# A change to a kernel

A Trainium2 kernel in raw Bass. Each change is traced through the code before it is run; then its result is given, and at the end why.

## The inputs

From the reference program:

~~~python
D_MODEL = 1024
BATCH = 1
SEQ = 512
DEPTH = 1
CHUNK = 64
N_MEM = 256
MIX_WIDTH = D_MODEL
M_WIDTH = MIX_WIDTH // 2
M_HEADS = 4
M_HDIM = M_WIDTH // M_HEADS
M_CONV = 4
F_BIAS_LO = 3.0
F_BIAS_HI = 6.0
R_WIDTH = MIX_WIDTH - M_WIDTH
R_HDIM = 64
R_HEADS = R_WIDTH // R_HDIM
R_DECAY_LORA = 64
R_AAA_LORA = 64
R_GATE_LORA = 160
DECAY_SCALE = math.exp(-0.5)
X_HEADS = 4
X_HDIM = D_MODEL // X_HEADS
D_FF = 2816
FFN_CONV = 3
NORM_EPS = 1e-6
GN_EPS = 64e-5
M_COLS = 4 * M_WIDTH + 2 * M_HEADS
R_COLS = 3 * R_WIDTH + R_DECAY_LORA + R_AAA_LORA + R_GATE_LORA
IN_COLS = M_COLS + R_COLS
MEM_LEN = 256
ROPE_THETA = 500000.0
EPS = 1e-6
NEG = -1e30
Q_BLOCK = 128
N_BRANCH = 3
BRANCH_WIDTH = 512
A_HEADS = 8
A_HEAD_DIM = 64
A_ROT = A_HEAD_DIM // 4
IDX_HEADS = 8
IDX_DIM = 64
IDX_ROT = IDX_DIM // 4
TOPK_MAX = 256
B_HEADS = 8
B_NOPE = 64
B_ROPE = 32
B_VDIM = 64
B_QK = B_NOPE + B_ROPE
B_Q_RANK = 384
B_KV_RANK = 256
M_HEAD_DIM = 128
_drawn_inputs = setup_inputs
def setup_inputs(seed=0):
    out = dict(first_inputs(seed))
    for name, value in second_inputs(seed + 1).items():
        if name != "x":
            out[name + "_2"] = value
    return out
def setup_inputs(seed=0):
    import zlib
    import numpy as np
    out = dict(_drawn_inputs(seed))
    spreads = {}
    factors = {'norm_mix': 2.811,
     'm_conv_b': 7.819,
     'm_norm_g': 6.73,
     'r_a0': 3.293,
     'r_kk': 8.0,
     'r_gn_g': 7.506,
     'r_gn_b': 6.72,
     'norm_x': 8.0,
     'norm_mem': 8.0,
     'norm_ffn': 3.866,
     'f_conv_b': 5.644,
     'norm_final': 2.756,
     'g_norm_2': 7.951,
     'g_qn_a_2': 8.0,
     'g_kn_a_2': 8.0,
     'g_cq_2': 8.0,
     'g_ckv_2': 8.0,
     'g_qn_b_2': 8.0,
     'g_kn_b_2': 8.0,
     'g_mem_2': 8.0,
     'g_qn_m_2': 8.0,
     'g_kn_m_2': 8.0}
    for name, (base, spread) in spreads.items():
        noise = np.random.default_rng([zlib.crc32(name.encode()), seed]).standard_normal(out[name].shape)
        drawn = base * np.exp(spread * noise) if base else spread * noise
        out[name] = __import__('jax').numpy.asarray(drawn.astype(out[name].dtype))
    for name, factor in factors.items():
        out[name] = (out[name] * factor).astype(out[name].dtype)
    return out
~~~

## The kernel

This version passes the check below. Parts that the changes do not touch are left out, as marked.

~~~python
import math
from collections import namedtuple
from contextlib import ExitStack, contextmanager
import numpy as np
import concourse.bass as bass
from concourse import mybir
F32 = mybir.dt.float32
F32R = mybir.dt.float32r
I32 = mybir.dt.int32
ALU = mybir.AluOpType
ACT = mybir.ActivationFunctionType
AX = mybir.AxisListType.X
P = 128
S = 512
D = 1024
DT = D // P
# ... lines 17 to 20 left out
NEG = -1e30
# ... lines 22 to 31 left out
XH, XHD = 4, 256
# ... lines 33 to 36 left out
AH, AHD, AROT = 8, 64, 16
# ... lines 38 to 52 left out
def padded(blocks, before=0):
# ... lines 54 to 96 left out
            plan.append(("branch", feature_tile("w_branch_2", m * P, P, BW, n * BW)))
# ... lines 98 to 213 left out
    def ge(self, n):
        return self.sem, self.base + n
    def all(self):
        return self.sem, self.base + self.total
class Kernel:
# ... lines 219 to 233 stand in the diff
    def sbuf(self, ctx, name, shape, dt=F32, high=False, streamed=False):
        size = -(-math.prod(shape[1:]) * 4 // 32) * 32
        phase = self.placed["parts"] if streamed else 0
        step = ROW if streamed else 32
        def begin(hole):
            return hole[1] - size - (hole[1] - size - phase) % step if high else hole[0] + (phase - hole[0]) % step
        fits = [(i, hole) for i, hole in enumerate(self.holes) if hole[0] <= begin(hole) <= hole[1] - size]
        i, hole = fits[-1 if high else 0]
        start = begin(hole)
        self.holes[i:i + 1] = [rest for rest in ((hole[0], start), (start + size, hole[1])) if rest[0] < rest[1]]
        ctx.callback(self.release, start, start + size)
        self.placed[name] = start
        return self.nc.alloc_sbuf_tensor_at(name, shape, dt, offset=start)
    def over(self, name, shape, dt, other, offset=0):
        return self.nc.alloc_sbuf_tensor_at(name, shape, dt, offset=self.placed[other] + offset)
    def release(self, start, end):
        holes = []
        for hole in sorted(self.holes + [(start, end)]):
# ... lines 252 to 333 left out
def feature_major(x, ktiles=DT, n=S):
    def emit(k, pe, t0, bank, arriving=None):
        for kt in range(ktiles):
            t = t0 + kt // 8
            if kt % 8 == 0:
                pe.wait_ge(*k.tile_ready(t))
            if arriving:
                pe.wait_ge(*arriving.ready(kt))
            hi, lo = k.slot(t)
            cols = slice((kt % 8) * P, (kt % 8 + 1) * P)
            last = product(k, bank[:, 0:n], Halves(hi[:, cols], lo[:, cols]), x[:, kt, 0:n], kt == 0, kt == ktiles - 1)
            if kt % 8 == 7 or kt == ktiles - 1:
                last.then_inc(k.tile_used, 1)
    return emit
# ... lines 348 to 354 stand in the diff
        count[job.engine] += 1
# ... lines 356 to 362 stand in the diff
                before(sp)
            k.prefetch(sp, k.used)
            if after:
                after(sp)
        @block.tensor
        def _(pe):
            if arriving:
                arriving.pe(pe)
            for i, (job, (t0, t1)) in enumerate(zip(jobs, slots)):
                assert all(k.plan[t][0] == job.name for t in range(t0, t1))
                if beside and i == beside_at[1]:
                    pe.wait_ge(*taken[jobs[beside.nt - 1].engine].ge(nth[beside.nt - 1]))
                    beside.pe_sums(pe)
                if beside and i == beside_at[2]:
                    if i > 4:
                        pe.wait_ge(*taken[jobs[4].engine].ge(nth[4]))
                    beside.pe_turns(pe)
                if i == 1 and arriving:
# ... lines 381 to 386 stand in the diff
            for i, (job, (t0, t1)) in enumerate(zip(jobs, slots)):
                if name == "act":
                    if beside and i in beside_at:
                        (beside.act_squares, beside.act_roots, beside.act_parts)[beside_at.index(i)](eng)
                    k.split_high(eng, t1 + LEAD)
                if job.engine == name:
                    eng.wait_ge(k.tile_used, t1)
                    job.take(eng, chain, k.banks[i % banks]).then_inc(*taken[name].inc())
                for j in ([i - 1] if i else []) + ([i] if i == len(jobs) - 1 else []):
                    if name == "act" and jobs[j].then:
                        eng.wait_ge(*taken[jobs[j].engine].ge(nth[j]))
                        jobs[j].then(eng)
        @block.scalar
        def _(act):
            if arriving:
# ... lines 402 to 408 left out
        def _(dve):
# ... lines 410 to 412 left out
            if beside:
                beside.dve(dve)
        @block.gpsimd
        def _(pool):
            if arriving:
                if slots[0][0]:
                    k.split_low(pool, slots[0][0] + LEAD)
                arriving.pool(pool)
            if beside:
                k.split_low(pool, slots[beside_at[0]][0] + LEAD)
                beside.pool_squares(pool)
                k.split_low(pool, slots[beside_at[2]][0] + LEAD)
                beside.pool_parts(pool)
            k.split_low(pool, k.used + LEAD)
class Background:
# ... lines 428 to 434 stand in the diff
        return (i - self.alone) % 6 if i >= self.alone else 6 + i % 2
    def pe(self, pe, steps):
        k = self.k
        for at in range(self.pe_at, min(self.pe_at + steps, DT * len(self.jobs))):
            i, kt = divmod(at, DT)
            t = self.tile(i)
            if kt == 0:
                assert k.plan[t][0] == self.jobs[i][0]
                pe.wait_ge(*k.tile_ready(t))
# ... lines 444 to 449 stand in the diff
            self.pe_at = at + 1
            if kt == DT - 1:
                last.then_inc(k.tile_used, 1)
                k.used += 1
    def tile(self, i):
        return self.first + i + (self.hole[1] if i >= self.hole[0] else 0)
    def take(self, act, i):
        act.wait_ge(self.k.tile_used, self.tile(i) + 1)
        self.k.nc.scalar.copy(self.jobs[i][1], self.k.banks[self.bank(i)]).then_inc(self.k.background_taken, 1)
    def act(self, act, steps):
        for at in range(self.act_at, min(self.act_at + steps, DT * len(self.jobs))):
            i, kt = divmod(at, DT)
            if kt == 0:
                if i:
# ... lines 464 to 473 stand in the diff
            @block.scalar
            def _(act):
                self.act(act, max(0, gating.tiles * DT + 1 - self.act_at))
                act.wait_ge(k.background_taken, self.taken + gating.tiles)
                gating.act_gated(act)
                if tables:
                    self.act(act, DT)
                    tables.act(act)
# ... lines 482 to 484 left out
            def _(dve):
                gating.dve(dve)
                if tables:
                    tables.dve(dve)
# ... lines 489 to 496 left out
class Idle:
    def pe(self, pe, steps):
        pass
    def act(self, act, steps):
        pass
def project_tokens(k, name, x, tokens, take, ktiles=DT, width=512, before=None):
# ... lines 503 to 506 left out
    out_taken = k.counter("bank_taken_act")
# ... lines 508 to 534 left out
class Norms:
# ... lines 536 to 543 left out
        self.tiles = [(g, first, last) + tile for g, (size, members) in enumerate(groups)
                      for first, last, tile in [(m == 0, m == len(members) - 1, t) for m, t in enumerate(members)]]
# ... lines 546 to 569 left out
        self.tiles = [tile[:4] + (dst[:, i, :],) + tile[5:] for i, tile in enumerate(self.tiles)]
# ... lines 571 to 575 left out
    def all_ready(self, pe):
        for i in range(max(0, len(self.tiles) - 2), len(self.tiles)):
            pe.wait_ge(*self.ready(i))
    def act(self, act, beside=None):
# ... lines 580 to 584 left out
    def act_squares(self, act, beside=None, begin=0, end=MAX_ROWS):
        k, nc, G, n, nt, per, tiles = self.k, self.k.nc, self.named, self.n, self.nt, self.per, self.tiles
# ... lines 587 to 600 left out
        k, nc, G, n, nt, per, tiles = self.k, self.k.nc, self.named, self.n, self.nt, self.per, self.tiles
# ... lines 602 to 606 left out
        k, nc, G, n, nt, per, tiles = self.k, self.k.nc, self.named, self.n, self.nt, self.per, self.tiles
# ... lines 608 to 617 left out
        k, nc, G, n, nt, per, tiles = self.k, self.k.nc, self.named, self.n, self.nt, self.per, self.tiles
# ... lines 619 to 630 left out
        k, nc, G, n, nt, per, tiles = self.k, self.k.nc, self.named, self.n, self.nt, self.per, self.tiles
# ... lines 632 to 640 left out
        k, nc, G, n, nt, per, tiles = self.k, self.k.nc, self.named, self.n, self.nt, self.per, self.tiles
# ... lines 642 to 652 left out
        k, nc, G, n, nt, per, tiles = self.k, self.k.nc, self.named, self.n, self.nt, self.per, self.tiles
# ... lines 654 to 686 left out
        k, nc, G, n, nt, per, tiles = self.k, self.k.nc, self.named, self.n, self.nt, self.per, self.tiles
# ... lines 688 to 696 left out
    def dve(self, dve, beside=None):
# ... lines 698 to 703 left out
        k, nc, G, n, nt, per, tiles = self.k, self.k.nc, self.named, self.n, self.nt, self.per, self.tiles
# ... lines 705 to 721 left out
        k, nc, G, n, nt, per, tiles = self.k, self.k.nc, self.named, self.n, self.nt, self.per, self.tiles
# ... lines 723 to 746 left out
        k, nc, G, n, nt, per, tiles = self.k, self.k.nc, self.named, self.n, self.nt, self.per, self.tiles
# ... lines 748 to 806 left out
class Gating:
    def __init__(self, k, y, z, sg, dst, tiles):
        self.k, self.y, self.z, self.sg, self.dst, self.tiles = k, y, z, sg, dst, tiles
    def act_gated(self, act):
        G = self.k.counter
        for t in range(self.tiles):
            self.k.nc.scalar.activation(self.z[:, t, :], self.z[:, t, :], ACT.Silu).then_inc(*G("silu_ready").inc())
# ... lines 814 to 822 stand in the diff
            dve.wait_ge(*self.k.counter("silu_ready").ge(t + 1))
            self.k.nc.vector.tensor_tensor(self.z[:, t, :], self.y[:, t, :], self.z[:, t, :],
                                           ALU.mult).then_inc(*self.k.counter("gated_ready").inc())
        for t in range(self.tiles):
            dve.wait_ge(*self.k.counter("high_made").ge(t + 1))
            self.k.nc.vector.tensor_tensor(self.dst.lo[:, t, :], self.z[:, t, :], self.dst.hi[:, t, :].bitcast(F32),
                                           ALU.subtract).then_inc(*self.k.counter("low_made").inc())
class Splitting:
    def __init__(self, k, src, dst, tiles):
        self.k, self.src, self.dst, self.tiles = k, src, dst, tiles
    def ready(self, t):
        return self.k.counter("low_made").ge(t + 1)
    def all_ready(self, pe):
        pe.wait_ge(*self.ready(self.tiles - 1))
# ... lines 837 to 841 left out
    def dve(self, dve):
        for t in range(self.tiles):
            dve.wait_ge(*self.k.counter("high_made").ge(t + 1))
            self.k.nc.vector.tensor_tensor(self.dst.lo[:, t, :], self.src[:, t, :], self.dst.hi[:, t, :].bitcast(F32),
                                           ALU.subtract).then_inc(*self.k.counter("low_made").inc())
# ... lines 847 to 849 left out
    def __init__(self, name, x, bank, engine, take, n=S, ktiles=DT):
        self.name, self.x, self.engine, self.do_take, self.n, self.ktiles = name, x, engine, take, n, ktiles
        self.tiles, self.banks = -(-ktiles // 8), [bank]
# ... lines 853 to 861 left out
    def __init__(self, name, x, tokens, banks, dst, ktiles=DT, width=512):
        self.name, self.x, self.banks, self.dst, self.ktiles, self.width = name, x, banks, dst, ktiles, width
        self.engine, self.nt, self.per = "act", tokens // P, SLOT // width
        self.tiles = ktiles // self.per
# ... lines 866 to 877 left out
class Fill:
    def __init__(self, k, jobs, arriving=None, first=None, early=None):
        self.k, self.jobs, self.arriving, self.at_pe, self.at_act = k, jobs, early or arriving, 0, 0
# ... lines 881 to 888 left out
    def taken(self, j):
        return self.counters[self.jobs[j].engine].ge(sum(job.engine == self.jobs[j].engine for job in self.jobs[:j + 1]))
    def pe(self, pe, steps):
        k = self.k
        for j, i in self.plan[self.at_pe:self.at_pe + steps]:
            job = self.jobs[j]
            t, ends = self.first[j] + job.steps[i][0], job.steps[i][1]
            if i == 0:
                before = {self.jobs[b].engine: b for b in range(j) if set(self.jobs[b].banks) & set(job.banks)}
                for b in before.values():
                    pe.wait_ge(*self.taken(b))
# ... lines 900 to 903 left out
            if j == 0 and self.arriving:
                pe.wait_ge(*self.arriving.ready(i))
# ... lines 906 to 939 left out
        tiles = [k.x[:, i, :] for i in range(4)] + [q[:, i, :] for q in qk for i in range(2)] + [k.y[:, i, :] for i in (6, 7)]
# ... lines 941 to 991 left out
def mlstm(k, h_in, arriving, early, qk, v, o, rkv, wa, gd, lora, lora_g, pairs, rooms, core, raw, norm):
# ... lines 993 to 1012 left out
    jobs = []
    for i, name in enumerate(names):
        bank = FILLS[i % 2]
# ... lines 1016 to 1092 left out
    def norm_functions(act, h, step):
        if step == 0:
# ... lines 1095 to 1098 left out
            nc.scalar.activation(rs, k.banks[DEN], ACT.Square, scale=math.sqrt(EPS)).then_inc(*G("den_ready").inc())
# ... lines 1100 to 1119 left out
    def norm_end(dve, chain, h):
        chain(nc.vector.scalar_tensor_tensor(out=hm[:], in0=hm[:], scalar=k.vec("m_norm_g", h), in1=rs, op0=ALU.mult, op1=ALU.mult))
        dve.wait_ge(*fill.taken(names.index(f"o{h}")))
        nc.vector.tensor_tensor(y[:, h, :], hm[:], o[:, h, :], ALU.mult).then_inc(*normed.inc())
    def weigh(dve, chain, n):
        h, j = divmod(n, ST)
        ed = e[:, n % 4, 0:width[j]]
        dve.wait_ge(*expd.ge(n + 1))
        dve.wait_ge(*sent.ge(n + 1))
        chain(nc.vector.scalar_tensor_tensor(out=ed, in0=k.banks[SCORE[n % 2]][:, 0:width[j]], scalar=MHD ** -0.5, in1=ed,
                                             op0=ALU.mult, op1=ALU.mult))
        nc.vector.tensor_tensor(e[:, n % 4, 0:P], e[:, n % 4, 0:P], k.const("key_le_query"), ALU.mult).then_inc(*prob.inc())
# ... lines 1132 to 1140 left out
    with k.stage() as block:
# ... lines 1142 to 1155 left out
        def _(pe):
# ... lines 1157 to 1168 left out
            pe.wait_ge(*fill.taken(VALUES))
# ... lines 1170 to 1382 left out
def shifted(k, dve, chain, bank, dst, mu, tile, rows=P, at=0):
# ... lines 1384 to 1502 left out
        self.units = [b.rearrange("p (e u t) -> p e u t", e=2, u=ST) for b in k.banks]
# ... lines 1504 to 1516 left out
def rwkv_core(k, pairs, lanes, step_T, gain, gd, lora_g, rkv, norm):
# ... lines 1518 to 1581 left out
        for bank, left, right in ((lane.new, lane.invT, lane.tmp), (lane.newT, lane.tmp, lane.invT)):
# ... lines 1583 to 1653 left out
    def dve_masks(dve, g, nth, step):
# ... lines 1655 to 1657 left out
        if step < 2:
            dve.wait_ge(*C("product_ready").ge(3 * g + step + 1))
            for e in range(2):
                dst = (lane.lbk, lane.mbk)[step]
                nc.vector.tensor_tensor(dst[:, e], lane.units[lane.banks(g).products[step][e]],
                                        over(k.const(("before", "upto")[step]), 2, ST), ALU.mult).then_inc(*C("masked_ready").inc())
# ... lines 1664 to 1712 left out
        bank = k.banks[gate_bank[p]]
# ... lines 1714 to 1808 left out
def rwkv_outputs(k, ctx, state, step_T, gain, rkv, decay, norm):
    nc, G = k.nc, k.counter
    half = [slice(0, CH), slice(CH, P)]
    bank = [b[:, 0:PAIRS * CH].rearrange("p (q v) -> p q v", q=PAIRS) for b in k.banks]
# ... lines 1813 to 1832 left out
    with k.stage() as block:
        @block.sync
        def _(sp):
# ... lines 1836 to 1839 left out
            sp.wait_ge(k.small_landed, k.small)
# ... lines 1841 to 1866 left out
        def _(act):
# ... lines 1868 to 1872 left out
            for p in range(PAIRS):
                fill.act(act, 4)
                act.wait_ge(*G("sums_ready").ge(PAIRS + p + 1))
                nc.scalar.activation(square[p], k.banks[p], ACT.Sqrt, bias=k.vec("gn_eps"), scale=1.0 / RHD).then_inc(*G("root_ready").inc())
# ... lines 1877 to 1907 left out
def add_to_x(k, name, x, ktiles=DT, tiles=1, arriving=None, before=None, after=None):
    nc = k.nc
    project(k, [Job(name, feature_major(x, ktiles), "dve", lambda e, c, b, m=m: nc.vector.tensor_tensor(
        k.x[:, m, :], k.x[:, m, :], b, ALU.add), tiles) for m in range(DT)], arriving, before, after)
class Unit:
    def __init__(self, pairs, keys, value, width, out, row=0, mask=None, scale=None):
# ... lines 1914 to 1920 stand in the diff
    turned, copied, summed, taken = G("turned_ready"), G("turned_taken"), G("sum_ready"), G("out_taken")
    NS, NB = 4, 3
    TURN, SUM = 3, 4
    with ExitStack() as ctx:
# ... lines 1925 to 1933 stand in the diff
                        if i >= NB:
                            pe.wait_ge(*expd.ge(i - NB + 1))
# ... lines 1936 to 1939 left out
                        background.pe(pe, pace)
# ... lines 1941 to 1948 left out
                    if 0 <= i - SUM and (i - SUM) % ST == ST - 1:
                        m, h, un = i - SUM, (i - SUM) // ST, units[i - SUM]
                        pe.wait_ge(*copied.ge(m + 1))
                        if h:
                            pe.wait_ge(*taken.ge(h))
# ... lines 1954 to 1961 left out
            def _(dve):
                chain = Chain(dve, G("dve_step"))
                for i in range(n + 1):
                    if i < n:
# ... lines 1966 to 1977 left out
                        else:
                            chain(nc.vector.tensor_reduce(st[:, 0:1], src, AX, ALU.max))
                            nc.vector.tensor_scalar(st[:, 1:2], st[:, 0:1], -scale, None, ALU.mult).then_inc(*maxed.inc())
# ... lines 1981 to 1988 left out
            def _(act):
                for i in range(n + SUM):
                    if i < n:
# ... lines 1992 to 1996 left out
                        nc.scalar.activation(s[:, i % NS, 0:un.keys], src, ACT.Exp, bias=small[:, i % NS, 1:2],
                                             scale=1.0 if un.mask is not None else scale,
                                             accum_out=small[:, i % NS, 2:3]).then_inc(*expd.inc())
# ... lines 2000 to 2008 left out
                    if 0 <= i - SUM and (i - SUM) % ST == ST - 1:
# ... lines 2010 to 2012 left out
                        nc.scalar.copy(un.out, k.banks[5][rows, :] if len(un.value) == 1 else
                                       k.psum[:, 5:7, :]).then_inc(*taken.inc())
# ... lines 2015 to 2023 left out
def attend_pairs(k, units, values, outs, background):
# ... lines 2025 to 2027 left out
    turned, copied, summed, taken = G("turned_ready"), G("turned_taken"), G("sum_ready"), G("out_taken")
    NS, NB, STEPS = 2 * ST, 3, 2
    TURN, SUM, OUT = 3, 4, 5
    with ExitStack() as ctx:
        s = k.sbuf(ctx, k.fresh("scores"), [P, 2, P * ST * (ST + 1) // 2])
        pT = k.sbuf(ctx, k.fresh("probT"), [P, 2, ST, S])
        small = k.sbuf(ctx, k.fresh("row_stats"), [P, NS, 4])
# ... lines 2035 to 2039 left out
        with k.stage() as block:
            @block.tensor
            def _(pe):
                for j in range(n + SUM):
# ... lines 2044 to 2051 left out
                    if sums_pair(j):
                        p = (j - SUM) // ST
                        pe.wait_ge(*copied.ge(2 * (j - SUM) + 2))
                        if p:
                            pe.wait_ge(*taken.ge(p))
# ... lines 2057 to 2073 left out
            def _(dve):
                chain = Chain(dve, G("dve_step"))
                for j in range(n + 1):
                    if j < n:
                        un = units[j]
                        dve.wait_ge(*scored.ge(j + 1))
                        for e, (q, key, scale) in enumerate(un.heads):
# ... lines 2081 to 2083 left out
                            nc.vector.tensor_tensor_reduce(out=scores(j, e), in0=k.banks[u % NB][:, 0:un.keys], in1=un.mask,
                                                           scale=scale, scalar=-2 * NEG, op0=ALU.add, op1=ALU.min,
                                                           accum_out=small[:, u % NS, 1:2]).then_inc(*maxed.inc())
# ... lines 2087 to 2095 left out
            def _(act):
                for j in range(n + SUM):
                    if j < n:
                        un = units[j]
                        for e in range(2):
                            u = 2 * j + e
                            act.wait_ge(*maxed.ge(u + 1))
                            nc.scalar.activation(scores(j, e), scores(j, e), ACT.Exp, bias=small[:, u % NS, 1:2],
                                                 scale=-1.0, accum_out=small[:, u % NS, 2:3]).then_inc(*expd.inc())
                    background.act(act, 1)
                    if sums_pair(j):
                        p = (j - SUM) // ST
                        act.wait_ge(*summed.ge(p + 1))
                        nc.scalar.copy(outs[p], k.banks[OUT]).then_inc(*taken.inc())
# ... lines 2110 to 2125 left out
class LateNorm:
    def __init__(self, k, h, gain, root, squares, total, bank):
        self.k, self.h, self.gain, self.root, self.squares, self.total, self.bank = k, h, gain, root, squares, total, bank
    def act_tile(self, act, m, free=None):
# ... lines 2130 to 2132 left out
        if m == 0 and free:
            act.wait_ge(*free)
# ... lines 2135 to 2137 left out
    def act_root(self, act):
        k, G = self.k, self.k.counter
        act.wait_ge(*G("summed").ge(1))
        k.nc.scalar.activation(self.root, k.banks[self.bank], ACT.Sqrt, bias=k.vec("eps"), scale=1.0 / D).then_inc(*G("rooted").inc())
# ... lines 2142 to 2158 left out
def queries(k, ctx, yh, h, q):
# ... lines 2160 to 2168 left out
    def bank(job):
        return k.banks[job % BANKS]
    def freed(pe, job):
        if job - BANKS >= DT:
            pe.wait_ge(*G("value_taken").ge(job - BANKS - DT + 1))
        elif job >= BANKS:
            pe.wait_ge(*G("added").ge(job - BANKS + 1))
    with k.stage() as block:
# ... lines 2177 to 2192 left out
        def _(dve):
# ... lines 2194 to 2200 left out
            for t in range(DT):
                dve.wait_ge(k.tile_used, first + t + 1)
                nc.vector.tensor_tensor(q[:, t, :], bank(DT + t), late.root, ALU.mult).then_inc(*G("value_taken").inc())
# ... lines 2204 to 2216 left out
def memory_attention(k, x_ctx, y_ctx):
    nc = k.nc
    with ExitStack() as ctx:
        h = halves(k, ctx, k.fresh("h"), [P, DT, S], high=True)
        o_ctx = ctx.enter_context(ExitStack())
        key, value = k.x_key, k.x_value
        with ExitStack() as q_ctx:
            q = k.sbuf(q_ctx, "x_query", [P, DT, S])
            queries(k, y_ctx, halves(k, y_ctx, "y_parts", [P, DT, S]), h, q)
            y_ctx.close()
            o = k.sbuf(o_ctx, "x_out", [P, DT, S])
            units = []
            for head in range(XH):
                for t in range(ST):
                    tok = slice(t * P, (t + 1) * P)
# ... lines 2232 to 2238 stand in the diff
    mem = halves(k, ctx, k.fresh("memory_normed"), [P, DT, MEM])
    return mem, Norms(k, ctx, [(D, [(raw[:, t, :], mem[:, t, :], P, k.vec(gain, t)) for t in range(DT)])], MEM,
                      landed=lambda i: k.small_load(), tag="memory_", sum_bank=sum_bank, turn_bank=turn_bank)
def conv_glu(k, h, o, o_ctx):
    oh = halves(k, o_ctx, "x_out_parts", [P, DT, S])
    o_ctx.close()
    with ExitStack() as ctx:
        with ExitStack() as act_ctx:
# ... lines 2247 to 2257 left out
def add_and_glu(k, o, oh, h, act_t, gate, raw, root, start):
# ... lines 2259 to 2272 left out
    def bank(job):
        return k.banks[job % BANKS]
# ... lines 2275 to 2277 left out
    def taken_before(pe, job):
# ... lines 2279 to 2281 left out
        elif job == 0:
            pe.wait_ge(*G("value_taken").ge(FT - 2))
        elif job == LATER - 3:
            pe.wait_ge(*G("value_taken").ge(FT - 1))
        elif job == LATER - 2:
            pe.wait_ge(*G("value_taken").ge(FT))
    def freed(pe, job):
        if DT <= job - BANKS:
            f, half = divmod(job - BANKS - DT, 2)
            pe.wait_ge(*(G("value_taken") if half else G("gate_taken")).ge(f + 1))
        elif job >= BANKS:
            pe.wait_ge(*G("added").ge(job - BANKS + 1))
    def times_value(dve, f):
# ... lines 2295 to 2299 left out
        nc.vector.tensor_tensor(g, bank(gate_job(f) + 1), g, ALU.mult).then_inc(*G("value_taken").inc())
    with k.stage() as block:
# ... lines 2302 to 2387 left out
        def high(act, f):
            act.wait_ge(*G("value_taken").ge(f + 1))
            nc.scalar.copy(act_t.hi[:, f, :], gate[:, f % GATES, :]).then_inc(*G("act_high").inc())
        @block.scalar
        def _(act):
# ... lines 2393 to 2396 left out
                late.act_tile(act, m, G("low_made").ge(DT))
# ... lines 2398 to 2423 left out
            small = start.y[:, 2, :]
# ... lines 2425 to 2451 left out
        self.count, self.before = count, before
    def ge(self, n):
        return self.count.ge(self.before + n)
# ... lines 2455 to 2499 left out
        self.ctx, self.h_ctx, self.branch, self.at, self.index = (ExitStack() for _ in range(5))
# ... lines 2501 to 2511 left out
class SecondNorm:
# ... lines 2513 to 2518 left out
    def act_tile(self, act, m):
# ... lines 2520 to 2525 left out
        nc.scalar.activation(self.squares[1] if m else self.totals[1], k.x[:, m, :], ACT.Square,
                             scale=k.vec("norm_final", m)).then_inc(*G("squared").inc())
# ... lines 2528 to 2541 left out
        for total, bank in zip(self.totals, banks):
            k.nc.tensor.matmul(k.banks[bank], k.const("ones"), total, start=True, stop=True).then_inc(*G("summed").inc())
    def act_first_root(self, act, bank):
        k, G = self.k, self.k.counter
        act.wait_ge(*G("summed").ge(2))
        k.nc.scalar.activation(self.root, k.banks[bank], ACT.Sqrt, bias=k.vec("eps"), scale=1.0 / D).then_inc(*G("rooted").inc())
    def act_second_root(self, act):
        k, G = self.k, self.k.counter
        act.wait_ge(*G("mean_ready").ge(1))
        k.nc.scalar.activation(self.step, self.step, ACT.Sqrt, bias=k.vec("eps"), scale=1.0 / D).then_inc(*G("rooted").inc())
# ... lines 2552 to 2592 left out
def select_keys(k, qk, qi, ki, wi, wiT, v, chosen, cos, sin, y, sg, gained_matrix, q_scale, background, fill):
    nc, G = k.nc, k.counter
    norms_ctx = ExitStack()
    with norms_ctx, ExitStack() as ctx:
# ... lines 2597 to 2639 left out
        def act_dots(act, t):
            keys = (t + 1) * P
            for h in range(AH):
# ... lines 2643 to 2646 left out
                nc.scalar.activation(r[:, i % 3, 0:keys], k.banks[i % DOTS][:, 0:keys], ACT.Relu,
                                     scale=AHD ** -0.5).then_inc(*G("relu_ready").inc())
# ... lines 2649 to 2768 left out
def close_branch(k, n, y, z, sg, merged, background, before=None):
    nc = k.nc
    def weigh(m):
        def take(dve, chain, bank):
            dve.wait_ge(*k.counter("gate_ready").ge(m + 1))
            chain(nc.vector.tensor_tensor(sg[:, m, :], bank, sg[:, m, :], ALU.mult))
            return nc.vector.tensor_tensor(merged[:, m, :], merged[:, m, :], sg[:, m, :], ALU.add)
        return take
    with ExitStack() as ctx:
# ... lines 2778 to 2785 stand in the diff
        self.key = k.sbuf(self.at, "b_k", [P, BH, S], high=True)
        self.c = self.key[:, 0:5, :]
# ... lines 2788 to 2795 left out
class LatentTables:
    def __init__(self, k, latent, room):
        self.k, self.latent = k, latent
        self.rope = RopeTables(k, None, "freq_b", latent.cos[:], latent.sin[:], room, room[:, 2, :].bitcast(I32),
                               landed=(k.small_landed, k.small + 16))
# ... lines 2801 to 2818 left out
def close_sparse(k, y, z, sg, merged, background, latent):
    nc, G = k.nc, k.counter
    c, ch, key, v, q = latent.c, latent.ch, latent.key, latent.v, k.x
    yh = Halves(*(k.over(f"a_gated_{part}", [P, 4, S], F32R, "x", i * 4 * S * 4) for i, part in enumerate(("hi", "lo"))))
    gating = Gating(k, y, z, sg, yh, 4)
# ... lines 2824 to 2837 left out
    def bank(job):
        return k.banks[job % BANKS]
# ... lines 2840 to 2861 left out
    with k.stage() as block:
# ... lines 2863 to 2866 left out
        def _(pe):
# ... lines 2868 to 2887 left out
            for pair in range(BH // 2):
# ... lines 2889 to 2892 left out
                if pair < BH // 2 - 1:
                    last.then_inc(*G("score_ready").inc())
# ... lines 2895 to 2899 left out
            for t in range(ST):
# ... lines 2901 to 2905 left out
                if t < ST - 1:
                    last.then_inc(*G("score_ready").inc())
# ... lines 2908 to 2918 left out
        def _(act):
# ... lines 2920 to 2927 left out
            def root(n):
                act.wait_ge(*G("summed").ge(n + 1))
                nc.scalar.activation(roots[n], k.banks[SUMS[n]], ACT.Sqrt, bias=k.vec("eps"),
                                     scale=1.0 / (P * group.count(n))).then_inc(*G("rooted").inc())
# ... lines 2932 to 2960 left out
            for pair in range(BH // 2):
                if pair < BH // 2 - 1:
                    act.wait_ge(*G("score_ready").ge(pair + 1))
# ... lines 2964 to 2971 left out
            for t in range(ST):
                if t < ST - 1:
                    act.wait_ge(*G("score_ready").ge(BH // 2 - 1 + t + 1))
# ... lines 2975 to 2981 left out
        def _(dve):
# ... lines 2983 to 2986 left out
            def weigh(m):
                dve.wait_ge(*G("gate_ready").ge(m + 1))
                dve.wait_ge(k.tile_used, first + m + 1)
                nc.vector.tensor_tensor(merged[:, m, :], bank(m), sg[:, m, :], ALU.mult).then_inc(*G("bank_taken_dve").inc())
# ... lines 2991 to 3133 left out
def latent_branch(k, merged, latent):
    nc = k.nc
    with ExitStack() as ctx:
# ... lines 3137 to 3152 left out
        close_branch(k, 1, y, z, sg, merged, background, before=lambda sp: k.load_small(sp, k.memory_rows, k.mem2T))
def close_memory(k, y, z, sg, merged, background):
    nc, G = k.nc, k.counter
    with ExitStack() as ctx:
        yh = halves(k, ctx, k.fresh("gated"), [P, 4, S])
        gating = Gating(k, y, z, sg, yh, 4)
        background.finish(gating)
        mh = k.h
# ... lines 3161 to 3167 stand in the diff
                for m in range(DT):
                    sp.wait_ge(*G("added").ge(m + 1))
                    sp.dma_start(k.out[:, m, :], k.x[:, m, :]).then_inc(k.stored, 16)
# ... lines 3171 to 3177 stand in the diff
                    if begin == 0:
                        pe.wait_ge(*k.tile_ready(out_first + m))
# ... lines 3180 to 3185 left out
                        last = product(k, k.banks[m], Halves(hi[:, cols], lo[:, cols]), mh[:, kt, :], kt == 0, kt == DT - 1)
                    if end == DT:
# ... lines 3188 to 3194 stand in the diff
                    nc.scalar.copy(mh.hi[:, m, :], merged[:, m, :]).then_inc(*G("merged_high").inc())
                k.split_high(act, k.used)
# ... lines 3197 to 3227 left out
    background = gates(k, "m2_z", z, sg)
# ... lines 3229 to 3359 left out
def build(nc, weights, vectors, constants, xT, memT, mem2T, lora, positions, out, plan, const_at, n_vec):
    with ExitStack() as ctx:
# ... lines 3362 to 3368 left out
        psum = ctx.enter_context(nc.psum_tensor("banks", [P, 8, 512], F32))
        k.psum = psum
        k.banks = [psum[:, b, :] for b in range(8)]
        k.landed = [ctx.enter_context(nc.semaphore(f"slot{i}_landed")) for i in range(SLOTS)]
        k.high_ready = ctx.enter_context(nc.semaphore("high_ready"))
        k.low_ready = ctx.enter_context(nc.semaphore("low_ready"))
        k.spilled = ctx.enter_context(nc.semaphore("spilled"))
        k.x_spill = nc.dram_tensor("x_spill", (P, DT, S), F32, kind="Internal").ap()
        k.xT, k.split_h, k.split_l, k.used_before, k.split_at_end = xT, 0, 0, 0, 0
        k.tile_used = ctx.enter_context(nc.semaphore("tile_used"))
        x_landed = [ctx.enter_context(nc.semaphore(f"x_half{i}_landed")) for i in range(2)]
        tables_landed = ctx.enter_context(nc.semaphore("tables_landed"))
        k.background_taken, k.taken_in_background = ctx.enter_context(nc.semaphore("background_taken")), 0
        k.small_landed = ctx.enter_context(nc.semaphore("small_landed"))
        k.stored = ctx.enter_context(nc.semaphore("out_stored"))
# ... lines 3384 to 3392 left out
        def load_tables(sp):
            sp.dma_start(k.consts[:, 2 * P:], constants[:, 2 * P:]).then_inc(tables_landed, 16)
# ... lines 3395 to 3401 stand in the diff
        start = memory_attention(k, x_ctx, y_ctx)
    second_block(k, start)
# ... lines 3404 to 3436 left out
~~~

## The check

Each version is built for the chip and then run in the instruction-level simulator with its race detector on. The run must end, and the outputs must be finite and agree with the reference within bounds. A version can fail by a data race, a semaphore race, a deadlock, NaN or inf, wrong values, a read of memory that it has not written, or a refusal by the build. The simulator fills memory that was never written with NaN and refuses most reads of bytes that still belong to an earlier tile.

## Change 1, to the kernel above

~~~diff
--- before.py
+++ after.py
@@ -219,15 +219,17 @@
     def __init__(self, nc, ctx):
         self.nc, self.ctx, self.counters, self.names = nc, ctx, {}, 0
         self.holes = [(-(-nc.sbuf_base // 32) * 32, nc.sbuf_top // 32 * 32)]
-        self.small, self.placed = 0, {}
+        self.small, self.placed, self.region = 0, {}, ExitStack()
     def counter(self, name):
         if name not in self.counters:
             self.counters[name] = Counter(self.ctx.enter_context(self.nc.semaphore(name)))
         return self.counters[name]
     @contextmanager
-    def stage(self):
-        with self.nc.Block() as block:
-            yield block
+    def stage(self, joined=False):
+        if not joined:
+            self.region.close()
+            self.block = self.region.enter_context(self.nc.Block())
+        yield self.block
         for s in self.counters.values():
             s.base += s.total
             s.total = 0
@@ -348,7 +350,7 @@
 class Job:
     def __init__(self, name, emit, engine, take, tiles=1, then=None):
         self.name, self.emit, self.engine, self.take, self.tiles, self.then = name, emit, engine, take, tiles, then
-def project(k, jobs, arriving=None, before=None, after=None, banks=8, beside=None, beside_at=None, first_act=None):
+def project(k, jobs, arriving=None, before=None, after=None, banks=8, beside=None, beside_at=None, first_act=None, free=None):
     taken = {"act": k.counter("bank_taken_act"), "dve": k.counter("bank_taken_dve")}
     count, nth, slots = {"act": 0, "dve": 0}, [], []
     for job in jobs:
@@ -356,7 +358,7 @@
         nth.append(count[job.engine])
         slots.append((k.used, k.used + job.tiles))
         k.used += job.tiles
-    with k.stage() as block:
+    with k.stage(joined=bool(free)) as block:
         @block.sync
         def _(sp):
             if before:
@@ -381,6 +383,8 @@
                     arriving.all_ready(pe)
                 if i >= banks:
                     pe.wait_ge(*taken[jobs[i - banks].engine].ge(nth[i - banks]))
+                elif free:
+                    free(pe, i)
                 job.emit(k, pe, t0, k.banks[i % banks], None if i else arriving)
         def take_out(eng, name):
             chain = Chain(eng, k.counter(f"{name}_step"))
@@ -428,7 +432,7 @@
     def __init__(self, k, jobs):
         self.k, self.jobs, self.first = k, jobs, k.used
         self.pe_at = self.act_at = 0
-        self.alone, self.hole = len(jobs), (len(jobs), 0)
+        self.alone, self.hole, self.joined = len(jobs), (len(jobs), 0), False
         self.taken = k.taken_in_background
         k.taken_in_background += len(jobs)
     def bank(self, i):
@@ -444,6 +448,8 @@
                 before = [j for j in range(i) if self.bank(j) == self.bank(i)]
                 if before:
                     pe.wait_ge(k.background_taken, self.taken + before[-1] + 1)
+                elif self.joined and self.bank(i) == 5:
+                    pe.wait_ge(*k.counter("out_taken").ge(0))
             hi, lo = k.slot(t)
             cols = slice(kt * P, (kt + 1) * P)
             last = product(k, k.banks[self.bank(i)], Halves(hi[:, cols], lo[:, cols]), k.h[:, kt, :], kt == 0, kt == DT - 1)
@@ -464,10 +470,16 @@
                     self.take(act, i - 1)
                 self.k.split_high(act, self.tile(i) + 1 + LEAD)
             self.act_at = at + 1
+    def left(self, pe, bank):
+        jobs = [i for i in range(len(self.jobs)) if self.bank(i) == bank]
+        if jobs:
+            pe.wait_ge(self.k.background_taken, self.taken + jobs[-1] + 1)
+        else:
+            pe.wait_ge(*self.k.counter("out_taken").ge(0))
     def finish(self, gating, tables=None):
         k, rest = self.k, DT * len(self.jobs)
-        self.alone = -(-self.pe_at // DT)
-        with k.stage() as block:
+        self.alone, self.joined = -(-self.pe_at // DT), not tables
+        with k.stage(joined=self.joined) as block:
             @block.tensor
             def _(pe):
                 self.pe(pe, rest)
@@ -814,9 +826,12 @@
         for t in range(self.tiles):
             act.wait_ge(*G("gated_ready").ge(t + 1))
             self.k.nc.scalar.copy(self.dst.hi[:, t, :], self.z[:, t, :]).then_inc(*G("high_made").inc())
-    def act_gates(self, act):
+    def all_ready(self, pe):
+        pe.wait_ge(*self.k.counter("low_made").ge(0))
+    def act_gates(self, act, background):
         G = self.k.counter
         for m in range(DT):
+            act.wait_ge(self.k.background_taken, background.taken + self.tiles + m + 1)
             self.k.nc.scalar.activation(self.sg[:, m, :], self.sg[:, m, :], ACT.Sigmoid).then_inc(*G("gate_ready").inc())
     def dve(self, dve):
         for t in range(self.tiles):
@@ -1914,7 +1929,7 @@
         self.scale = scale
         self.pairs, self.keys, self.value, self.width, self.out, self.row, self.mask = (
             pairs, keys, value, width, out, row, mask)
-def attend(k, units, scale, background=Idle(), pace=0):
+def attend(k, units, scale, background=Idle(), pace=0, free=None):
     nc, G = k.nc, k.counter
     n = len(units)
     scored, maxed, expd, scaled = G("score_ready"), G("max_ready"), G("exp_ready"), G("prob_ready")
@@ -1925,9 +1940,11 @@
         s = k.sbuf(ctx, k.fresh("scores"), [P, NS, S])
         pT = k.sbuf(ctx, k.fresh("probT"), [P, 2, max(un.keys for un in units) // P, S])
         small = k.sbuf(ctx, k.fresh("row_stats"), [P, NS, 4])
-        with k.stage() as block:
+        with k.stage(joined=bool(free)) as block:
             @block.tensor
             def _(pe):
+                if free:
+                    pe.wait_ge(*free)
                 for i in range(n + SUM):
                     if i < n:
                         un = units[i]
@@ -2232,7 +2249,7 @@
                     units.append(Unit([(q[:, 2 * head + j, tok], key[:, 2 * head + j, :]) for j in range(2)], MEM,
                                       [lambda c, head=head, j=j: value[:, c, (2 * head + j) * P:(2 * head + j + 1) * P] for j in range(2)],
                                       P, o[:, 2 * head:2 * head + 2, :]))
-            attend(k, units, XHD ** -0.5)
+            attend(k, units, XHD ** -0.5, free=k.counter("value_taken").ge(0))
         x_ctx.close()
         return conv_glu(k, h, o, o_ctx)
 def normed_memory(k, ctx, raw, gain, sum_bank=0, turn_bank=4):
@@ -2778,8 +2795,15 @@
         yh = halves(k, ctx, k.fresh("gated"), [P, 4, S])
         gating = Gating(k, y, z, sg, yh, 4)
         background.finish(gating)
-        project(k, [Job("branch", feature_major(yh, 4), "dve", weigh(m)) for m in range(DT)], before=before,
-                first_act=gating.act_gates)
+        def load(sp):
+            sp.wait_ge(*k.counter("score_ready").ge(0))
+            before(sp)
+        def free(pe, i):
+            if i == 0:
+                gating.all_ready(pe)
+            background.left(pe, i)
+        project(k, [Job("branch", feature_major(yh, 4), "dve", weigh(m)) for m in range(DT)], before=load,
+                first_act=lambda act: gating.act_gates(act, background), free=free)
 class Latent:
     def __init__(self, k):
         self.at, self.c_ctx, self.key_ctx = ExitStack(), ExitStack(), ExitStack()
@@ -3161,7 +3185,7 @@
         first, out_first = k.used, k.used + DT
         k.used = out_first + DT
         assert [k.plan[t][0] for t in range(first, k.used)] == ["branch"] * DT + ["w_out_2"] * DT
-        with k.stage() as block:
+        with k.stage(joined=True) as block:
             @block.sync
             def _(sp):
                 k.prefetch(sp, k.used)
@@ -3171,7 +3195,9 @@
                 sp.wait_ge(k.stored, 16 * DT)
             @block.tensor
             def _(pe):
+                gating.all_ready(pe)
                 for m in range(DT):
+                    background.left(pe, m)
                     feature_major(yh, 4)(k, pe, first + m, k.banks[m])
                 parts = [(m, 0, DT - 2) for m in range(3)] + [(m, DT - 2, DT) for m in range(3)] + [(m, 0, DT) for m in range(3, DT)]
                 for m, begin, end in parts:
@@ -3188,7 +3214,7 @@
                         last.then_inc(k.tile_used, 1)
             @block.scalar
             def _(act):
-                gating.act_gates(act)
+                gating.act_gates(act, background)
                 for m in range(DT):
                     k.split_high(act, first + m + 1 + LEAD)
                     act.wait_ge(*G("merged_ready").ge(m + 1))
@@ -3395,7 +3421,8 @@
         k.x_spilled = [(sem, 32) for sem in x_landed]
         k.load_inputs, k.load_tables, k.tables_landed = load_inputs, load_tables, (tables_landed, 48)
         k.inputs_landed = lambda i: (tables_landed, 32) if i is None else (x_landed[i * 2 // DT], 16)
-        stages(k)
+        with k.region:
+            stages(k)
 def stages(k):
     with ExitStack() as x_ctx, ExitStack() as y_ctx:
         mixer(k, x_ctx, y_ctx)
~~~

### Trace

**Step 1. The hunks.**
- `Kernel.__init__` and `stage`: add `region` and `joined`. A joined stage keeps the open Block and every other stage closes it first. Counter bases still advance after each stage.
- `project`: `free=None`, a joined stage when it is given, and `free(pe, i)` for job i below `banks`.
- `Background`: a `joined` flag, a wait on `out_taken` at the first use of bank 5, a new `left(pe, bank)`, and a joined `finish` without tables.
- `Gating`: `all_ready` on `low_made`, and `act_gates(act, background)` with a wait on `background_taken`.
- `attend`: `free`, waited once on PE.
- `memory_attention`: passes `value_taken.ge(0)`.
- `close_branch`: `load` waits on `score_ready`; `free` and `first_act` are changed.
- `close_memory`: joined, with `all_ready`, `left` and the new `act_gates` call.
- `build`: `with k.region: stages(k)`.

**Step 2. Do bases survive a joined stage?**
After each yield, `s.base += s.total` and `s.total = 0` run even when the Block stays open. The printed `ge` is `self.base + n`, so `ge(0)` in the following stage means all increments of every earlier stage. If `low_made` had base b and gained 4 in `finish`, the next stage's `ge(0)` waits for b+4, which is the last `lo` tile. The targets are right provided engine bodies are emitted when decorated. The Block's own code is not printed, so a second body per engine in one Block remains an unseen builder matter.

**Step 3. `memory_attention`: PE enters `attend` without a barrier.**
The new wait is `pe.wait_ge(*free)`, with `value_taken` at its base. The writer is the loop in `queries`, `nc.vector.tensor_tensor(q[:, t, :], bank(DT + t), late.root, ...)`, for t = 0..7. The eighth increment follows all eight reads of PSUM and all eight writes of q. The earlier "added" jobs are earlier on the same VectorE queue, and the Trainium skill page on VectorE's neighbours in PSUM calls the ScalarE and VectorE queues strict FIFO. Banks 0..6 are therefore drained before the first score. The LateNorm bank is read by `act_root`, whose "rooted" precedes use of `late.root`, so it is drained as well.

**Step 4. Can the new scores buffer or `x_out` hit `y_parts` or the root while they are read?**
`y_ctx.close()` frees the space before `o` and `s` are allocated. The first writes into `s`, `small` and `pT` depend on a score from PE, after the wait. PE's own reads of `yh` lie before the q products whose tiles VectorE waited for (`k.tile_used, first + t + 1`). Reads of `late.root` precede the eighth `value_taken`. The write of `o` waits for the sums, later still. This closes for VectorE, PE and the printed ScalarE work; the rest of the body of `queries` is left out.

**Step 5. `finish` on PE after attention: banks 0 to 7.**
`bank(i)` gives 6 or 7 below `alone` and `(i - alone) % 6` from there. The first job past `alone` takes bank 0.
- Banks 0..2 hold scores and 3..4 transposes in `attend` (`NB = 3`).
- For the last output in `attend`, m = n-1, PE waits `copied.ge(m + 1)`, thus for all n copies. In `attend_pairs` it waits `copied.ge(2 * (j - SUM) + 2)`, thus 2n.
- Each copy follows its transpose, which follows its probabilities and hence the score read. Banks 0..4 are free by the time PE arrives.
- Bank 5 is read by the last `nc.scalar.copy(un.out, ...)` or `copy(outs[p], k.banks[OUT])`, with no later wait in `attend`. The added `elif self.joined and self.bank(i) == 5` waits for `out_taken`.

Is the `elif` skipped when `before` is nonempty? Then an earlier job on bank 5 already made the wait. Banks 6 and 7 stay with `background_taken`.

**Step 6. Gating data in the joined `finish`.**
`act.wait_ge(k.background_taken, self.taken + gating.tiles)` comes before Silu on z, as before. VectorE reads y after `silu_ready`; ScalarE issued the last attention copy into y earlier on its FIFO queue. `yh` may reuse `scores`, `probT` or `row_stats`: `yh.hi` is written by ScalarE after the copy that waited `summed`, so PE's reads of `probT` are over. `yh.lo` is written by VectorE after `high_made`. Every route into the reused bytes passes through the last sum.

**Step 7. `close_branch`, PE.**
For i = 0, `free` waits `low_made` complete, then `left(pe, 0)`. For i = 0..7, `left` waits for the last background job on that bank, or for `out_taken` if there is none. With eight jobs and `banks=8`, `i >= banks` never occurs, so each of the eight banks gets its wait. An unused bank among 0..4 was shown drained in step 5. These waits name ScalarE increments issued in the earlier `finish` body, so no cycle arises there.

**Step 8. `act_gates`.**
The background has four z tiles and, by `self.tiles + m + 1`, eight gate tiles: the largest target is taken+12. The Sigmoid on `sg[:, m, :]` thus waits for the copy that wrote it. Does ScalarE wait for itself unmet? The tail of `finish` on ScalarE (lines 482 to 484) is left out; it must issue the remaining takes, since the passing Sigmoid read those tiles. Both printed callers pass `background`. Whether `close_sparse` calls `act_gates` in its left-out lines cannot be read; the printed part shows no such call.

**Step 9. `load(sp)`.**
`before` loads `k.memory_rows` through SP. The barrier after attention is gone, and `score_ready.ge(0)` now orders it. That completes when PE has finished every score product, so q and key bytes are dead. Bytes of `probT`, value or scores would not be. Where `memory_rows` lies is in left-out lines 3137 to 3152, so this is the weakest line. A count of PE alone increments this semaphore, so no foreign increment meets the wait.

**Step 10. `close_memory`.**
PE waits `all_ready`, then `left(pe, m)` for banks 0..7. ScalarE writes `mh.hi`, which is `k.h.hi`, the operand of the background products. It waits `merged_ready`, which follows branch product m, itself later on PE than every background product. The skill page on TensorE says matmuls start and complete in program order, so the overwrite is safe. Output banks are reused under the old VectorE waits.

**Step 11. Slots and splits.**
`prefetch`, `split_high` and `split_low` bodies are left out, along with how `used_before` and `split_at_end` enter them. A wait skipped there on the strength of a barrier would become a race; the printed lines show none.

**Step 12. Forecast.**
Each removed barrier has a matching wait in the printed code: banks by `left` and `out_taken`, q by `value_taken`, `yh` by `low_made`, gates by `background_taken`. No added wait closes a cycle. The riskiest new access is the load into `k.memory_rows`, closed only as far as `sp.wait_ge(*k.counter("score_ready").ge(0))` covers its old tenants; a data race there is the main alternative. The forecast is a pass.

Verdict before the run: it passes the check (chance of passing: 69 in 100).

### Result

The version passed the check. It also gave the right result on a Trainium2 chip.

## Why change 1 passed

A near version failed with a data race:

~~~text
RaceCondition: Single-core race (core 0)
READ(b_gate_12848) without proper synchronization with prior op WRITE(b_gate_12848) which is Activation instruction #872, but this READ is only synchronized with Activation instructions through #871.
Prior Instruction I-13952 : ACT TensorCopy wait:S[tile_used]>=200 out=[dt.float32@b_gate_12848_set+2048:[[4096, 128], [1, 512]]] in=[dt.float32@banks_set+512:[[4096, 128], [1, 512]]]  update:S[background_taken]++1
Current Instruction I-14151 : ACT Activation out=[dt.float32@b_gate_12848_set+2048:[[4096, 128], [1, 512]]] in=[dt.float32@b_gate_12848_set+2048:[[4096, 128], [1, 512]], 0, 1, 0] func=ActivationFunctionType.Sigmoid  update:S[gate_ready]++1
~~~

From that version to this one:

~~~diff
--- before.py
+++ after.py
@@ -829,7 +829,8 @@
     def all_ready(self, pe):
         pe.wait_ge(*self.k.counter("low_made").ge(0))
-    def act_gates(self, act):
+    def act_gates(self, act, background):
         G = self.k.counter
         for m in range(DT):
+            act.wait_ge(self.k.background_taken, background.taken + self.tiles + m + 1)
             self.k.nc.scalar.activation(self.sg[:, m, :], self.sg[:, m, :], ACT.Sigmoid).then_inc(*G("gate_ready").inc())
     def dve(self, dve):
@@ -2803,5 +2804,5 @@
             background.left(pe, i)
         project(k, [Job("branch", feature_major(yh, 4), "dve", weigh(m)) for m in range(DT)], before=load,
-                first_act=gating.act_gates, free=free)
+                first_act=lambda act: gating.act_gates(act, background), free=free)
 class Latent:
     def __init__(self, k):
@@ -3214,5 +3215,5 @@
             @block.scalar
             def _(act):
-                gating.act_gates(act)
+                gating.act_gates(act, background)
                 for m in range(DT):
                     k.split_high(act, first + m + 1 + LEAD)
~~~

The joined stage in `close_branch` removes the barrier between two ScalarE instructions. The background's `take` copies a gate projection into `sg`, and `act_gates` then runs Sigmoid over the same tile. Queue order alone does not order that read after that write. The line that does is `act.wait_ge(self.k.background_taken, background.taken + self.tiles + m + 1)`. With four z jobs ahead of eight gate jobs, the largest target is `background.taken` + 12.

The near version lacked that line, and the message names the pair. I-13952, a ScalarE TensorCopy that increments `background_taken`, writes `b_gate_12848_set+2048`. I-14151, the Sigmoid that increments `gate_ready`, reads the same bytes, synchronized only through #871 while the copy is #872. At 512 elements a tile this is gate tile 4, so m = 4 and the wait is for `background.taken` + 9, which includes that copy.

The deciding rule is the message's. The VectorE skill page agrees for same-engine reads, with a ScalarE case measured stale: an accumulator output used as the next `scale`. In the kernel before the change `with k.stage() as block` opened a new Block between `finish` and the Sigmoids. `close_memory` has the same hazard and passes `background` too; the near version lacked the wait there too, but its message names only `b_gate_12848`.

The trace in hindsight. The forecast was right. Step 8 decided it: it tied each Sigmoid to the copy that wrote its tile and counted to taken+12, though step 12 ranked the `k.memory_rows` load as riskier. Step 7 is false in "These waits name ScalarE increments issued in the earlier `finish` body": `free` also waits on `low_made`, which VectorE increments, `left` can wait on `out_taken`, incremented in the attention stage, and `background.act` there can issue takes as well; they still come earlier. Step 12's "Each removed barrier has a matching wait in the printed code" went further than step 9, which could not see where `memory_rows` lies. Step 5's transpose banks, step 8's remaining takes, and steps 9 and 11 rested on left-out lines. The result settles them for these runs: no race was reported, and the chip gave the right result.

To carry over. When a change joins two stages and drops the barrier, check each ScalarE read of bytes that ScalarE itself wrote in the earlier stage. It needs a wait that covers that tile's own write, such as one on the writer's semaphore counted to that write, or an explicit drain.
